# A change to a kernel

A Trainium2 kernel in raw Bass for eight cores. Each change is traced through the code before it is run; then its result is given, and at the end why.

## The inputs

From the reference program:

~~~python
D_MODEL = 1024
BATCH = 1
SEQ = 16384
DEPTH = 1
HEAD_DIM = 64
ATTN_GROUPS = ((128, 1), (512, 4), (2048, 16))
HEADS_PER_GROUP = 4
N_ATTN_HEADS = HEADS_PER_GROUP * len(ATTN_GROUPS)
ATTN_WIDTH = N_ATTN_HEADS * HEAD_DIM
ATTN_OUT_WIDTH = HEADS_PER_GROUP * HEAD_DIM
POOL_WINDOWS = (2, 4, 8, 16)
POOL_GROUP_WIDTH = D_MODEL // 16
POOL_WIDTH = POOL_GROUP_WIDTH * len(POOL_WINDOWS)
N_BRANCHES = 2
IN_WIDTH = 3 * ATTN_WIDTH + POOL_WIDTH + N_BRANCHES * D_MODEL
FFN_HIDDEN = -(-8 * D_MODEL // (3 * 256)) * 256
ROPE_THETA = 10000.0
EPS = 1e-6
NEG_INF = -1e30
kernel_name = "hybrid_dilated_attn_pool_gated_swiglu"
def setup_inputs(seed: int = 0) -> dict:
    key = jax.random.key(seed)
    ks = jax.random.split(key, 13)
    f32 = jnp.float32
    def w(k, shape, fan_in):
        return jax.random.normal(k, shape, f32) * (fan_in ** -0.5)
    def gain(k, n):
        return 1.0 + 0.1 * jax.random.normal(k, (DEPTH, n), f32)
    return {
        "x": jax.random.normal(ks[0], (BATCH, SEQ, D_MODEL), f32),
        "g_pre_mix": gain(ks[1], D_MODEL),
        "w_in": w(ks[2], (DEPTH, D_MODEL, IN_WIDTH), D_MODEL),
        "w_pool_mix": w(ks[3], (DEPTH, len(POOL_WINDOWS), POOL_GROUP_WIDTH, POOL_GROUP_WIDTH), POOL_GROUP_WIDTH),
        "pool_scale": gain(ks[4], POOL_WIDTH),
        "w_proj_attn": w(ks[5], (DEPTH, ATTN_OUT_WIDTH, D_MODEL), ATTN_OUT_WIDTH),
        "w_proj_pool": w(ks[6], (DEPTH, POOL_WIDTH, D_MODEL), POOL_WIDTH),
        "w_out": w(ks[7], (DEPTH, D_MODEL, D_MODEL), D_MODEL),
        "g_post_mix": gain(ks[8], D_MODEL),
        "g_pre_ffn": gain(ks[9], D_MODEL),
        "w_gate_up": w(ks[10], (DEPTH, D_MODEL, 2 * FFN_HIDDEN), D_MODEL),
        "w_down": w(ks[11], (DEPTH, FFN_HIDDEN, D_MODEL), FFN_HIDDEN),
        "g_post_ffn": gain(ks[12], D_MODEL),
    }
~~~

## The kernel

This version passes the check below. Parts that the changes do not touch are left out, as marked.

~~~python
import numpy as np
import concourse.bass as bass
import concourse.mybir as mybir
from concourse.bass_utils import run_bass_kernel_spmd
F32 = mybir.dt.float32
BF16 = mybir.dt.bfloat16
AF = mybir.ActivationFunctionType
ALU = mybir.AluOpType
NCORES = 8
S = 16384
D = 1024
T = S // NCORES
NT = T // 128
HT = 2048
FF = 2816
NJ = FF // 128
EPS = 1e-6
KB = 1024
DEBUG_TAPS = False
class Ev:
    __slots__ = ("sem", "val")
    def __init__(self, sem, val):
        self.sem = sem
        self.val = val
class Eng:
    def __init__(self, name):
        self.name = name
        self.ops = []
        self.meta = []
        self.sem = None
        self.count = 0
        self.seen = {}
    def wait(self, *evs):
        for ev in evs:
            if ev is None:
                continue
            if isinstance(ev, (list, tuple)):
                self.wait(*ev)
                continue
            key = id(ev.sem)
            if self.seen.get(key, 0) >= ev.val:
                continue
            self.seen[key] = ev.val
            sem, val = ev.sem, ev.val
            self.meta.append(("wait", id(sem), val))
            self.ops.append(lambda e, sem=sem, val=val: e.wait_ge(sem, val))
    def op(self, fn, waits=(), signal=True):
        self.wait(*waits)
        if signal:
            self.count += 1
            sem, val = self.sem, self.count
            self.meta.append(("inc", id(sem), 1))
            self.ops.append(lambda e, fn=fn, sem=sem: fn(e).then_inc(sem, 1))
            return Ev(sem, val)
        self.ops.append(lambda e, fn=fn: fn(e))
        return None
    def last(self):
        return Ev(self.sem, self.count) if self.count else None
    def dma(self, out, in_, dsem, waits=(), **kw):
        self.wait(*waits)
        dsem.count += 16
        sem = dsem.sem
        self.meta.append(("inc", id(sem), 16))
        self.ops.append(lambda e, out=out, in_=in_, sem=sem, kw=kw: e.dma_start(out=out, in_=in_, **kw).then_inc(sem, 16))
        return Ev(sem, dsem.count)
class DSem:
    def __init__(self, sem):
        self.sem = sem
        self.count = 0
class Prog:
# ... lines 71 to 83 left out
    def new_sem(self, name):
        cm = self.nc.semaphore(name)
        h = cm.__enter__()
        self._ctx.append(cm)
        return h
    def dsem(self, name):
        return DSem(self.new_sem(name))
    def sb(self, name, shape, dtype, off):
        esz = 2 if dtype == BF16 else 4
        n = 1
        for s_ in shape[1:]:
            n *= s_
        assert off % 32 == 0, (name, off)
        assert off + n * esz <= ARENA_BYTES, (name, off, n * esz)
        self.nsb += 1
        return self.nc.alloc_sbuf_tensor_at("%s_%d" % (name, self.nsb), list(shape), dtype, offset=ARENA_BASE + off)
    def barrier(self):
        evs = [e.last() for e in self.cengs]
        for e in self.engs:
            e.wait(*evs)
# ... lines 104 to 130 left out
            def _(e):
                for f in self.pe.ops:
                    f(e)
            @block.scalar
            def _(e):
                for f in self.act.ops:
                    f(e)
            @block.vector
            def _(e):
                for f in self.dve.ops:
                    f(e)
            @block.gpsimd
            def _(e):
                for f in self.pool.ops:
                    f(e)
            @block.sync
            def _(e):
                for f in self.sp.ops:
                    f(e)
        for cm in reversed(self._ctx):
            cm.__exit__(None, None, None)
ARENA_BASE = 18432
ARENA_BYTES = 229376 - ARENA_BASE
class Ring:
    def __init__(self, items):
        self.items = list(items)
        self.free = [None] * len(self.items)
        self.i = 0
    def get(self):
        k = self.i % len(self.items)
        self.i += 1
        return k, self.items[k], self.free[k]
    def release(self, k, ev):
        self.free[k] = ev
def build_program(taps=(), stop_after=None):
    nc = bass.Bass("TRN2", target_bir_lowering=False)
    def din(name, shape, dt=F32):
        return nc.dram_tensor(name, list(shape), dt, kind="ExternalInput").ap()
# ... lines 169 to 173 left out
    wu_d = din("wu", [2, 128, 8, 128])
    wg_d = din("wg", [8, 128, 2, 8, 128])
    wmix_d = din("wmix", [4, 64, 64])
    wpa_d = din("wpa", [128, 2, D])
    wpp_d = din("wpp", [128, 2, D])
    wout_d = din("wout", [128, 8, D])
    wgu_d = din("wgu", [NJ, 128, 2, 8, 128])
    wdn_d = din("wdn", [128, NJ, D])
    cpk_d = din("cpk", [128, 52])
    gpost_d = din("gpost", [128, D])
    gfin_d = din("gfin", [128, D])
    cos_d = din("cost", [128, HT + T])
    sin_d = din("sint", [128, HT + T])
    ident_d = din("ident", [128, 128])
    rotm_d = din("rotm", [128, 128])
    masks_d = din("masks", [128, 3, 512])
    out_d = nc.dram_tensor("out", [T, D], F32, kind="ExternalOutput").ap()
    x1s_d = nc.dram_tensor("x1s", [T, D], F32, kind="Internal").ap()
    tap_d = {}
    for name, shape, dt in taps:
        tap_d[name] = nc.dram_tensor("tap_" + name, list(shape), dt, kind="ExternalOutput").ap()
    P = Prog(nc)
    pe, act, dve, pool, sp = P.pe, P.act, P.dve, P.pool, P.sp
    d_tap = P.dsem("d_tap")
    def tap(name, ap):
        if name not in tap_d:
            return
        P.barrier()
        nd = len(tap_d[name].shape)
        idx = tuple(slice(None) for _ in range(nd))
        evt = sp.dma(tap_d[name][idx], ap, d_tap)
        for e_ in P.engs:
            e_.wait(evt)
    def finish():
        P.barrier()
        P.run()
        pscm.__exit__(None, None, None)
        return nc
    pscm = nc.psum_tensor("ps", [128, 8, 512], F32)
    ps = pscm.__enter__()
    bank_free = [None] * 8
    o = 0
    def take(nbytes):
        nonlocal o
        r = o
        o += (nbytes + 63) // 64 * 64
        return r
    ident = P.sb("ident", [128, 128], BF16, take(256))
    rotm = P.sb("rotm", [128, 128], BF16, take(256))
# ... lines 223 to 235 left out
    R_HT = take(32 * KB)
    R_K = take(35328)
    R_Q = take(24 * KB)
    R_V = take(36480)
    R_W = take(24 * KB)
    R_WS = take(8 * KB)
    R_ST = take(17 * KB)
    R_ZT = take(8 * KB)
    R_YP = take(8 * KB)
    R_PT = take(4 * KB)
    R_END = o
    assert o + 4 * KB <= ARENA_BYTES, o
    hT = P.sb("hT", [128, 8, 2048], BF16, R_HT)
    kT = [P.sb("kT0", [128, 2, 2176], BF16, R_K),
          P.sb("kT1", [128, 2, 2560], BF16, R_K + 8704),
          P.sb("kT2", [128, 2, 4096], BF16, R_K + 8704 + 10240)]
    KOFF = [1920, 1536, 0]
    qT = P.sb("qT", [128, 6, 2048], BF16, R_Q)
    R_X = R_V + 8 * KB
    v_part = [(0, 16, P.sb("vA0", [128, 16, 4, 64], BF16, R_V)), (16, 48, P.sb("vA1", [128, 32, 4, 64], BF16, R_X)),
              (48, 69, P.sb("vA2", [128, 21, 4, 64], BF16, R_X + 16512))]
    def v_blk(blk):
        for lo, hi, t in v_part:
            if lo <= blk < hi:
                return t[:, blk - lo, :, :]
    d_c = P.dsem("d_const")
    ev_const = act.dma(cpk[:, :], cpk_d[:, :], d_c)
    act.wait(ev_const)
    ev_ms1 = dve.op(lambda e: e.memset(nhalf[:, :], -0.5))
    ev_ms3 = dve.op(lambda e: e.memset(onesb[:, :], 1.0))
    ev_ms4 = dve.op(lambda e: e.memset(wmixb[:, :, :], 0.0))
    pool.wait(ev_ms1)
    dve.wait(ev_const)
    wqk = P.sb("wqk", [128, 12, 8, 128], BF16, R_W)
    wvr = P.sb("wvr", [128, 3, 8, 256], BF16, R_YP)
    wu_t = [P.sb("wu%d" % i, [128, 8, 128], BF16, R_WS + i * 2 * KB) for i in range(2)]
    wld_ev = {}
    wld_sem = {}
    def wload(group, out, in_, waits=()):
        if group not in wld_sem:
            wld_sem[group] = P.dsem("d_w_" + group)
        wld_ev[group] = pool.dma(out, in_, wld_sem[group], waits=list(waits))
    def load_wk(g):
        for c in (6 + 2 * g, 7 + 2 * g):
            wload("wk%d" % g, wqk[:, c, :, :], wk_d[c - 6])
    def load_wv(g):
        wload("wv%d" % g, wvr[:, 2 - g, :, :], wv_d[g])
    def load_wq(g):
        for c in (2 * g, 2 * g + 1):
            wload("wq%d" % g, wqk[:, c, :, :], wq_d[c])
    wload("ident", ident[:, :], ident_d[:, :])
    pe.wait(wld_ev["ident"])
    ss_col = [0]
    rstd_mode = {"act": False}
    def rstd_chain(ev_ss, col):
        if rstd_mode["act"]:
            e1 = act.op(lambda e: e.activation(out=msA[:, col:col + 1], in_=ssA[:, col:col + 1], func=AF.Sqrt, scale=1.0 / D, bias=EPS), waits=[ev_ss])
            return dve.op(lambda e: e.reciprocal(out=rsA[:, col:col + 1], in_=msA[:, col:col + 1]), waits=[e1])
        e1 = pool.op(lambda e: e.tensor_scalar(out=msA[:, col:col + 1], in0=ssA[:, col:col + 1], scalar1=1.0 / D, scalar2=EPS,
                                               op0=ALU.mult, op1=ALU.add), waits=[ev_ss])
        e2 = pool.op(lambda e: e.tensor_tensor(out=rsA[:, col:col + 1], in0=msA[:, col:col + 1], in1=nhalf[:, :], op=ALU.pow), waits=[e1])
        return e2
    NXB = 10
# ... lines 299 to 304 left out
    def sq_accum(in_ap, col, waits, jl=None, st=None):
        jl = junks if jl is None else jl
        st = junk_st if st is None else st
        k = st["i"] % 2
        st["i"] += 1
        ev = act.op(lambda e: e.activation(out=jl[k][:, :], in_=in_ap, func=AF.Square, accum_out=ssA[:, col:col + 1]),
                    waits=list(waits) + [st["ev"][k]])
        st["ev"][k] = ev
        return ev
    d_x = [P.dsem("d_x%d" % i) for i in range(NXB + 4)]
    xst_free = [None] * (NXB + 4)
    xsb_free = [None, None, None]
    tr_ring = Ring([0, 1])
    hTh = P.sb("hTh", [128, 8, 2048], BF16, R_Q)
    NTH = HT // 128
    hTf = P.sb("hTf", [128, 8, 1024], F32, R_HT)
    xld, xcol, xss, xrs, xsc, hev = {}, {}, {}, {}, {}, {}
    def x_buf(i):
        n = i - NTH
        if n < 0:
            return i % NXB, xst[i % NXB][:, :].rearrange("p (a b) -> p a b", a=2)
        if 4 <= n < 8:
            return NXB + n - 4, hTf[:, 2 * (n - 4):2 * (n - 4) + 2, 512:1024]
        return n % 4, xst[n % 4][:, :].rearrange("p (a b) -> p a b", a=2)
    def x_load(i):
        xb, buf = x_buf(i)
        src = xh[i * 128:(i + 1) * 128, :] if i < NTH else xo[(i - NTH) * 128:(i - NTH + 1) * 128, :]
        xld[i] = sp.dma(buf, src.rearrange("p (a b) -> p a b", a=2), d_x[xb], waits=[xst_free[xb]])
    def t_sq(i):
        col = xcol[i] = ss_col[0] % 48
        ss_col[0] += 1
        jk = junk_st["i"] % 2
        junk_st["i"] += 1
        ev = act.op(lambda e: e.activation(out=junks[jk][:, :].rearrange("p (a b) -> p a b", a=2), in_=x_buf(i)[1], func=AF.Square,
                                           accum_out=ssA[:, col:col + 1]), waits=[xld[i], junk_st["ev"][jk]])
        junk_st["ev"][jk] = ev
        if i < NTH:
            xrs[i] = rstd_chain(ev, col)
        else:
            xss[i] = act.op(lambda e: e.activation(out=msA[:, col:col + 1], in_=ssA[:, col:col + 1], func=AF.Sqrt, scale=1.0 / D, bias=EPS), waits=[ev])
    def t_rc(i):
        col = xcol[i]
        xrs[i] = dve.op(lambda e: e.reciprocal(out=rsA[:, col:col + 1], in_=msA[:, col:col + 1]), waits=[xss[i]])
    def t_xs(i, on_act):
        xb, buf = x_buf(i)
        b3, col = i % 3, xcol[i]
        dst = xsb[b3][:, :].rearrange("p (a b) -> p a b", a=2)
        if on_act:
            ev = act.op(lambda e: e.activation(out=dst, in_=buf, func=AF.Copy, scale=rsA[:, col:col + 1]), waits=[xrs[i], xsb_free[b3]])
        else:
            ev = dve.op(lambda e: e.tensor_scalar(out=dst, in0=buf, scalar1=rsA[:, col:col + 1], scalar2=None, op0=ALU.mult),
                        waits=[xrs[i], xsb_free[b3]])
        xst_free[xb] = ev
        xsc[i] = ev
    def t_tr(i):
        b3 = i % 3
        k_, bank, fr = tr_ring.get()
        psb = ps[:, bank, :].bitcast(BF16).rearrange("p (k t) -> p k t", k=8)
        pe.wait(xsc[i], fr)
        for k in range(8):
            ev_tr = pe.op(lambda e, k=k: e.transpose(out=psb[:, k, :], in_=xsb[b3][:, k * 128:(k + 1) * 128], identity=ident[:, :]),
                          signal=(k == 7))
        xsb_free[b3] = ev_tr
        dst, c0 = (hTh, i * 128) if i < NTH else (hT, (i - NTH) * 128)
        ew = [xsc[t] for t in (range(6, NTH) if i < NTH + 8 else range(NTH + 4, NTH + 8))] if i >= NTH else []
        ev_ev = dve.op(lambda e: e.tensor_tensor(out=dst[:, :, c0:c0 + 128], in0=psb,
                                                 in1=gpre[:, :].unsqueeze(2).to_broadcast([128, 8, 128]), op=ALU.mult), waits=[ev_tr] + ew)
        tr_ring.release(k_, ev_ev)
        bank_free[bank] = ev_ev
        hev[i] = ev_ev
    pj_ring = Ring([2, 3, 4, 5, 6, 7])
    def proj_fm(wfn, rhsfn, n, extra_waits=()):
        k_, bank, fr = pj_ring.get()
        pe.wait(fr, bank_free[bank], *extra_waits)
        ev = None
        for k in range(8):
            ev = pe.op(lambda e, k=k: e.matmul(ps[:, bank, 0:n], lhsT=wfn(k), rhs=rhsfn(k), start=(k == 0), stop=(k == 7)),
                       signal=(k == 7))
        return k_, bank, ev
    RS = R_V + 8 * KB
# ... lines 385 to 391 left out
    cs_left = [0, 0]
    def load_tables(b, col0, nuse):
        assert cs_left[b] == 0
        cs_left[b] = nuse
        sp.dma(cs[b][0][:, :], cos_d[:, col0:col0 + 512], d_cs[b], waits=[cs_free[b]])
        return b, sp.dma(cs[b][1][:, :], sin_d[:, col0:col0 + 512], d_cs[b])
    DIL = (1, 4, 16)
    def q_dst(c, b):
        g = c // 2
        if g == 0:
            return qT[:, c, b * 512:(b + 1) * 512]
        n = 512 // DIL[g]
        return qT[:, c, :].rearrange("p (r L) -> p r L", r=DIL[g])[:, :, b * n:(b + 1) * n]
    def k_dst(g, pr, e0, n):
        if g == 0:
            return kT[0][:, pr, e0 - KOFF[0]:e0 - KOFF[0] + n]
        j0 = (e0 - KOFF[g]) // DIL[g]
        return kT[g][:, pr, :].rearrange("p (r L) -> p r L", r=DIL[g])[:, :, j0:j0 + n // DIL[g]]
    rope_state = {"pending": None, "u": 0, "qb_free": [None, None], "t1_free": [None, None], "t2_free": [None, None]}
    def rope_flush():
        pd = rope_state["pending"]
        rope_state["pending"] = None
        if pd is None:
            return
        (ub, n, g, bankA, kA, evA, ev_qb, csb, t0, ev_cs, dst) = pd
        kB, bankB, frB = pj_ring.get()
        ev_rot = pe.op(lambda e: e.matmul(ps[:, bankB, 0:n], lhsT=rotm[:, :], rhs=qb_t[ub][:, 0:n], start=True, stop=True),
                       waits=[ev_qb, frB, bank_free[bankB], wld_ev["rotm"]])
        rope_state["qb_free"][ub] = ev_rot
        ev_t1 = dve.op(lambda e: e.tensor_tensor(out=t1_t[ub][:, 0:n], in0=ps[:, bankA, 0:n], in1=cs[csb][0][:, t0:t0 + n], op=ALU.mult),
                       waits=[evA, ev_qb, ev_cs, rope_state["t1_free"][ub]])
        ev_t2 = dve.op(lambda e: e.tensor_tensor(out=t2_t[ub][:, 0:n], in0=ps[:, bankB, 0:n], in1=cs[csb][1][:, t0:t0 + n], op=ALU.mult),
                       waits=[ev_rot, rope_state["t2_free"][ub]])
        pj_ring.release(kA, ev_t1)
        bank_free[bankA] = ev_t1
        pj_ring.release(kB, ev_t2)
        bank_free[bankB] = ev_t2
        cs_free[csb] = ev_t2
        cs_left[csb] -= 1
        i0, i1 = t1_t[ub][:, 0:n], t2_t[ub][:, 0:n]
        if g:
            i0, i1 = (t.rearrange("p (j r) -> p r j", r=DIL[g]) for t in (i0, i1))
        ev_o = pool.op(lambda e: e.tensor_tensor(out=dst, in0=i0, in1=i1, op=ALU.add), waits=[ev_t1, ev_t2])
        rope_state["t1_free"][ub] = ev_o
        rope_state["t2_free"][ub] = ev_o
        rope_state["out"] = ev_o
    def rope_unit(chunk, src, n, g, tab, dst, waits, t0=0):
        u = rope_state["u"]
        rope_state["u"] += 1
        ub = u % 2
        k_, bank, ev = proj_fm(lambda k: wqk[:, chunk, k, :], lambda k: src[:, k, :], n, waits)
        ev_qb = act.op(lambda e: e.activation(out=qb_t[ub][:, 0:n], in_=ps[:, bank, 0:n], func=AF.Copy),
                       waits=[ev, rope_state["qb_free"][ub]])
        rope_flush()
        rope_state["pending"] = (ub, n, g, bank, k_, ev, ev_qb, tab[0], t0, tab[1], dst)
    def v_block(wv_tile, g, tok_ap_fn, blk, extra_waits=(), evac="act"):
        k_, bank, fr = pj_ring.get()
        pe.wait(fr, bank_free[bank], *extra_waits)
        ev = None
        for k in range(8):
            ev = pe.op(lambda e, k=k: e.matmul(ps[:, bank, 0:256], lhsT=tok_ap_fn(k), rhs=wv_tile[:, 2 - g, k, :], start=(k == 0), stop=(k == 7)),
                       signal=(k == 7))
        src = ps[:, bank, 0:256].rearrange("p (h d) -> p h d", h=4)
        if evac == "act":
            ev2 = act.op(lambda e: e.activation(out=v_blk(blk), in_=src, func=AF.Copy), waits=[ev])
        else:
            ev2 = dve.op(lambda e: e.tensor_copy(out=v_blk(blk), in_=src), waits=[ev])
        pj_ring.release(k_, ev2)
        bank_free[bank] = ev2
        return ev2
    def blk_idx(g, s_, m):
        if g == 0:
            return 48 if m == 0 else 31 + m
        if g == 1:
            return 49 + s_ if m == 0 else 16 + 4 * s_ + (m - 1)
        return 53 + s_ if m == 0 else s_
    def k_halo(tab, g, e0, n, t0=0):
        return [lambda pr=pr: rope_unit(6 + 2 * g + pr, hTh[:, :, e0:e0 + n], n, g, tab, k_dst(g, pr, e0, n),
                                        [wld_ev["wk%d" % g], [hev[t] for t in range(e0 // 128, (e0 + n) // 128)]], t0) for pr in range(2)]
    def v_halo(g, r, evac):
        v_block(wvr, g, lambda k: hTh[:, k, KOFF[g] + r:2048:DIL[g]], blk_idx(g, r, 0), extra_waits=[wld_ev["wv%d" % g]], evac=evac)
    for i in range(4):
        x_load(i)
    tab_h = [load_tables(0, 0, 2)]
    for i in range(4, NXB):
        x_load(i)
    tab_h.append(load_tables(1, 512, 2))
    wplan = {0: [lambda: load_wk(2)], 1: [lambda: wload("rotm", rotm[:, :], rotm_d[:, :])], 4: [lambda: load_wv(2)],
             8: [lambda: load_wk(1)], 10: [lambda: load_wk(0)], 12: [lambda: load_wv(1)], 14: [lambda: load_wv(0)],
             16: [lambda: load_wq(0)], 17: [lambda: load_wq(2)], 18: [lambda: load_wq(1)]}
    k2 = []
    for s_ in range(NTH + 3):
        if s_ < NTH:
            t_sq(s_)
        for f in wplan.get(s_, ()):
            f()
        if 0 <= s_ - 3:
            t_tr(s_ - 3)
            if s_ >= 7 and s_ % 4 == 3:
                k2 = k_halo(tab_h[s_ // 4 - 1], 2, 512 * (s_ // 4 - 1), 512)
            if k2:
                k2.pop(0)()
            elif s_ >= 9 and s_ % 4 == 1:
                rope_flush()
                if s_ == 9:
                    tab_h.append(load_tables(0, 1024, 2))
                if s_ == 13:
                    tab_h.append(load_tables(1, 1536, 6))
        i = s_ - 2
        if 0 <= i < NTH:
            t_xs(i, i % 3 == 0)
            if i + NXB < NTH:
                x_load(i + NXB)
            if 10 <= i < 14:
                x_load(NTH + i - 10)
    xst_free[NXB:] = [[xsc[t] for t in range(6, NTH)]] * 4
    for n in range(4, 8):
        x_load(NTH + n)
    k2 = k_halo(tab_h[3], 2, 1536, 512)
    k1 = k_halo(tab_h[3], 1, 1536, 512)
    k0 = k_halo(tab_h[3], 0, 1920, 128, 384)
    own = NTH
    own_k = [0]
    def own_tick():
        k = own_k[0]
        own_k[0] += 1
        if 0 <= k - 1 < NT:
            t_rc(own + k - 1)
        if 0 <= k - 3 < NT:
            t_tr(own + k - 3)
        if 0 <= k - 2 < NT:
            n = k - 2
            t_xs(own + n, True)
            if n < 4:
                x_load(own + n + 8)
            elif 8 <= n < 12:
                x_load(own + n + 4)
        if k < NT:
            t_sq(own + k)
    k2[0]()
    own_tick()
    k2[1]()
    for r in range(16):
        v_halo(2, r, "dve")
        if r == 1:
            rope_flush()
            tab_own = load_tables(0, HT, 12)
        if r % 3 == 2:
            own_tick()
        if r == 5:
            for c in range(2):
                wload("wu", wu_t[c][:, :, :], wu_d[c])
    k1[0]()
    own_tick()
    k1[1]()
    for r in range(4):
        v_halo(1, r, "dve")
        if r == 1:
            rope_flush()
    own_tick()
    for f in k0:
        f()
    v_halo(0, 0, "dve")
    own_tick()
    rope_flush()
    for c in range(2):
        k_, bank, ev = proj_fm(lambda k, c=c: wu_t[c][:, k, :], lambda k: hTh[:, k, 2032:2048], 16, [wld_ev["wu"]])
        ev2 = dve.op(lambda e, c=c, bank=bank: e.tensor_copy(out=uh[:, c, :], in_=ps[:, bank, 0:16]), waits=[ev])
        pj_ring.release(k_, ev2)
        bank_free[bank] = ev2
    ev_hTh = pe.last()
    pool.wait(ev_hTh)
    L = 2064
    LH = 1040
    Xc = [P.sb("X0", [128, L], F32, R_ST + 8256), P.sb("X1", [128, L], F32, R_ST)]
    Yc = [P.sb("Y0", [128, LH], F32, R_X + 8 * KB), P.sb("Y1", [128, LH], F32, R_ST + 8256)]
# ... lines 568 to 572 left out
    def u_unit(c, b):
        k_, bank, ev = proj_fm(lambda k: wu_t[c][:, k, :], lambda k: hT[:, k, b * 512:(b + 1) * 512], 512)
        ev2 = act.op(lambda e: e.activation(out=Xc[c][:, 16 + b * 512:16 + (b + 1) * 512], in_=ps[:, bank, 0:512], func=AF.Copy),
                     waits=[ev])
        pj_ring.release(k_, ev2)
        bank_free[bank] = ev2
        ev_X[c].append(ev2)
    wload("masks", masks[:, :, :], masks_d[:, :, :])
    for g in range(4):
        c, hf = g // 2, g % 2
        wload("wmix", wmixb[64 * hf:64 * hf + 64, c, 64 * hf:64 * hf + 64], wmix_d[g, :, :], waits=[ev_ms4])
    rope_ev = {}
    for b in range(4):
        tab = tab_own
        order = (6, 10, 7, 11, 8, 9, 0, 4, 1, 5, 2, 3) if b < 3 else (10, 4, 11, 5, 8, 2, 9, 3, 6, 0, 7, 1)
        for n, c in enumerate(order):
            g = c // 2 % 3
            dst = q_dst(c, b) if c < 6 else k_dst(g, c % 2, HT + b * 512, 512)
            rope_unit(c, hT[:, :, b * 512:(b + 1) * 512], 512, g, tab, dst,
                      [wld_ev["w%s%d" % ("q" if c < 6 else "k", g)], [hev[own + 4 * b + t] for t in range(4)]])
            rope_ev[order[n - 1]] = rope_state["out"]
            if n == 0 and b < 3:
                tab_own = load_tables((b + 1) % 2, HT + (b + 1) * 512, 12)
            if b < 2 and n % 2 == 1 and n < 10:
                own_tick()
            if b == 1 and n == 11:
                act.wait(pe.last())
                dve.wait(pe.last(), act.last())
                for c2 in range(2):
                    ev_X[c2].append(dve.op(lambda e, c2=c2: e.tensor_copy(out=Xc[c2][:, 0:16], in_=uh[:, c2, :])))
            if b > 1 and n % 3 == 2:
                u_unit(b - 2, n // 3)
    assert own_k[0] == NT + 3
    rope_flush()
    rope_ev[order[-1]] = rope_state["out"]
    ev_qk = pe.last()
    ev_rope = [ev_qk, dve.last(), pool.last()]
    def window_half(eng, c, hh):
        Y, Z, X, t0 = Yc[c], Zc[c], Xc[c], 1024 * hh
        n = 4 if c else 2
        st = {}
        def y1():
            st[0] = eng.op(lambda e: e.tensor_tensor(out=Y[:, 1:LH], in0=X[:, t0 + 1:t0 + LH], in1=X[:, t0:t0 + LH - 1], op=ALU.add),
                           waits=ev_X[c] + [ev_z0 if c else None, ev_wz[c]])
        def z1():
            p0 = 0 if c else 64
            st[1] = eng.op(lambda e: e.tensor_tensor(out=Z[p0:128, 3:LH], in0=Y[p0:128, 3:LH], in1=Y[p0:128, 1:LH - 2], op=ALU.add), waits=[st[0]])
        def y2():
            st[2] = eng.op(lambda e: e.tensor_tensor(out=Y[:, 7:LH], in0=Z[:, 7:LH], in1=Z[:, 3:LH - 4], op=ALU.add), waits=[st[1]])
        def z2():
            st[3] = eng.op(lambda e: e.tensor_tensor(out=Z[64:128, 15:LH], in0=Y[64:128, 15:LH], in1=Y[64:128, 7:LH - 8], op=ALU.add), waits=[st[2]])
        def mean(p0):
            S = Z if p0 else Y
            p1 = p0 + 64
            ev = dve.op(lambda e: e.scalar_tensor_tensor(out=zT[p0:p1, c, t0:t0 + 1024], in0=S[p0:p1, 16:LH], scalar=invw[p0:p1, c:c + 1],
                                                         in1=X[p0:p1, t0 + 16:t0 + LH], op0=ALU.mult, op1=ALU.subtract), waits=[st[n - 1]])
            if hh == 0:
                ev = dve.op(lambda e: e.tensor_tensor(out=S[p0:p1, 16:32], in0=S[p0:p1, 16:32], in1=invc[p0:p1, c, :], op=ALU.mult), waits=[ev])
                ev = dve.op(lambda e: e.tensor_tensor(out=zT[p0:p1, c, 0:16], in0=S[p0:p1, 16:32], in1=X[p0:p1, 16:32], op=ALU.subtract), waits=[ev])
            ev_wz[c] = ev
        return [y1, z1, y2, z2][:n], [lambda: mean(0), lambda: mean(64)]
    ev_z0 = []
    ev_wz = [None, None]
    def v_own(g, s_, m, evac="act"):
        if g == 0:
            cols = slice((m - 1) * 128, m * 128)
        elif g == 1:
            cols = slice(512 * (m - 1) + s_, 512 * m, 4)
        else:
            cols = slice(s_, 2048, 16)
        v_block(wvr, g, lambda k: hT[:, k, cols], blk_idx(g, s_, m), evac=evac)
    def pool_mix(c, b):
        k_, bank, fr = pj_ring.get()
        ev = pe.op(lambda e: e.matmul(ps[:, bank, 0:512], lhsT=wmixb[:, c, :], rhs=zT[:, c, b * 512:(b + 1) * 512], start=True, stop=True),
                   waits=[fr, bank_free[bank], wld_ev["wmix"], ev_wz[c]])
        ev2 = act.op(lambda e: e.activation(out=ypool[:, c, b * 512:(b + 1) * 512], in_=ps[:, bank, 0:512], func=AF.Copy,
                                            scale=pscale[:, c:c + 1]), waits=[ev])
        pj_ring.release(k_, ev2)
        bank_free[bank] = ev2
    acc = P.sb("acc", [128, 2, 2, 2048], F32, R_W)
    PT = [P.sb("PT%d" % i, [128, 2, 512], BF16, off) for i, off in enumerate((R_END, R_END + 2 * KB, R_X + 6 * KB, R_YP))]
    pt_free = [None] * 4
    def pt_slot(u):
        return u % 3 if u < 18 or u % 3 < 2 else 3
    s_ring = Ring([(0, 1), (2, 3)])
    o_ring = Ring([4, 5])
    pj_ring = Ring([6, 7])
    dve.wait(wld_ev["masks"])
    def kcol(g, s_, slot, prev):
        m = 0 if prev else 1
        if g == 0:
            kb = 4 * s_ + slot + m
            return slice(kb * 128, (kb + 1) * 128), blk_idx(0, 0, kb)
        if g == 1:
            return slice(s_ * 640 + 128 * (slot + m), s_ * 640 + 128 * (slot + m + 1)), blk_idx(1, s_, slot + m)
        r = 4 * s_ + slot
        return slice(r * 256 + 128 * m, r * 256 + 128 * (m + 1)), blk_idx(2, r, m)
    def att_scores(u):
        g, s_, half, pr = units[u]
        ks, (b0, b1), frS = s_ring.get()
        pe.wait(frS, bank_free[b0], bank_free[b1], rope_ev[2 * g + pr], rope_ev[6 + 2 * g + pr])
        for sl in range(2):
            slot = 2 * half + sl
# ... lines 676 to 683 left out
        k3 = pt_slot(u)
        ev_e = act.op(lambda e: e.activation(out=PT[k3][:, :, :], in_=ps[:, b0:b0 + 2, :], func=AF.Exp, scale=0.125), waits=[ev, pt_free[k3]])
        s_ring.release(ks, ev_e)
        bank_free[b0] = ev_e
# ... lines 688 to 691 left out
    def att_apply(u):
        g, s_, half, pr = units[u]
        k3 = pt_slot(u)
        ko, bank, frO = o_ring.get()
# ... lines 696 to 720 left out
        if g == 2:
            ev2 = act.op(lambda e: e.activation(out=dst, in_=src, func=AF.Copy), waits=[ev])
            acc0[0] = ev2
        else:
            ev2 = dve.op(lambda e: e.tensor_tensor(out=dst, in0=src, in1=dst, op=ALU.add), waits=[ev, acc0[0]])
            if g == 0 and half:
                acc_ev[(pr, s_)] = ev2
# ... lines 728 to 736 left out
    def norm_inv(b):
        tok = slice(b * 512, (b + 1) * 512)
        ev_ln = act.op(lambda e: e.activation(out=acc[:, 1, :, tok], in_=acc[:, 1, :, tok], func=AF.Ln), waits=[acc_ev[(0, b)], acc_ev[(1, b)]])
        norm_ev[b] = act.op(lambda e: e.activation(out=acc[:, 1, :, tok], in_=acc[:, 1, :, tok], func=AF.Exp, scale=-1.0), waits=[ev_ln])
    def norm_mul(b):
        tok = slice(b * 512, (b + 1) * 512)
        ev_oT[b] = dve.op(lambda e: e.tensor_tensor(out=oT2[:, :, tok], in0=acc[:, 0, :, tok], in1=acc[:, 1, :, tok], op=ALU.mult),
                          waits=[norm_ev[b], acc_ev[(0, b)], acc_ev[(1, b)], ev_q2])
# ... lines 745 to 884 left out
    def pair_ap(pr_):
        return ps[:, pr_[0]:pr_[0] + 2, :].rearrange("p a b -> p (a b)")
    x1_store_ev = {}
    h2_ev = {}
    def wout_stage1(i):
        b = i % 4
        ev_x = sp.dma(xin[b][:, :], xo[i * 128:(i + 1) * 128, :], d_xi[b], waits=[xin_free[b]] + ev_merge)
        kp, pr_, frp = pair_ring.get()
        pe.wait(frp, bank_free[pr_[0]], bank_free[pr_[1]], ev_wo, ev_mT[i // 4])
        ev = None
        for hf in range(2):
            for k in range(8):
                ev = pe.op(lambda e, k=k, hf=hf, pr_=pr_: e.matmul(ps[:, pr_[0] + hf, :], lhsT=mT[:, k, i * 128:(i + 1) * 128], rhs=wout[:, k, hf * 512:(hf + 1) * 512],
                                                                  start=(k == 0), stop=(k == 7)), signal=(k == 7 and hf == 1))
        return (i, b, kp, pr_, ev, ev_x)
    def norm_part(pr_, ev_mm, col, gvec, ev_g, b):
        yap = pair_ap(pr_)
        ev_sq = sq_accum(yap, col, [ev_mm], junks2, junk_st2)
        ev_rs = rstd_chain(ev_sq, col)
        ev_t = dve.op(lambda e: e.scalar_tensor_tensor(out=tb[b][:, :], in0=yap, scalar=rsA[:, col:col + 1], in1=gvec[:, :], op0=ALU.mult, op1=ALU.mult),
                      waits=[ev_rs, tb_free[b], ev_g])
        return ev_t
    def add_part(ev_t, xres, ev_xres, outbuf, out_free, b):
        ev_o = pool.op(lambda e: e.tensor_tensor(out=outbuf[:, :], in0=tb[b][:, :], in1=xres[:, :], op=ALU.add), waits=[ev_t, ev_xres, out_free])
        tb_free[b] = ev_o
        return ev_o
    def norm_res(pr_, ev_mm, col, gvec, ev_g, xres, ev_xres, outbuf, out_free, b):
        ev_t = norm_part(pr_, ev_mm, col, gvec, ev_g, b)
        ev_o = add_part(ev_t, xres, ev_xres, outbuf, out_free, b)
        return ev_t, ev_o
    def wout_stage2a(st):
        (i, b, kp, pr_, ev_mm, ev_x) = st
        col = ss_col[0] % 48
        ss_col[0] += 1
        ev_t = norm_part(pr_, ev_mm, col, gpost, ev_gp, i % 3)
        pair_ring.release(kp, ev_t)
        bank_free[pr_[0]] = ev_t
        bank_free[pr_[1]] = ev_t
        return (i, b, ev_t, ev_x)
    def wout_stage2add(st):
        (i, b, ev_t, ev_x) = st
        xb = i % 3
        ev_o = add_part(ev_t, xin[b], ev_x, x1b[xb], x1b_free[xb], i % 3)
        xin_free[b] = ev_o
        ev_st = sp.dma(x1s_d[i * 128:(i + 1) * 128, :], x1b[xb][:, :], d_x1o[xb], waits=[ev_o])
        x1_store_ev[i] = ev_st
        return (i, xb, ev_o, ev_st)
    def wout_stage2b1(st):
        (i, b, ev_o, ev_st) = st
        col2 = ss_col[0] % 48
        ss_col[0] += 1
        ev_sq = sq_accum(x1b[b][:, :], col2, [ev_o], junks2, junk_st2)
        ev_rs = rstd_chain(ev_sq, col2)
        return (i, b, ev_st, col2, ev_rs)
    def wout_stage2b2(st):
        (i, b, ev_st, col2, ev_rs) = st
        b2 = i % 2
        ev_xs = dve.op(lambda e: e.tensor_scalar(out=xs2[b2][:, :], in0=x1b[b][:, :], scalar1=rsA[:, col2:col2 + 1], scalar2=None, op0=ALU.mult),
                       waits=[ev_rs, xs2_free[b2]])
        x1b_free[b] = [ev_xs, ev_st]
        return (i, b2, ev_xs)
    def wout_stage2tr(st):
        (i, b2, ev_xs) = st
        k_, bank, fr = tr_ring2.get()
# ... lines 949 to 1000 left out
    def issue_gu(idx):
        hf, j = loads[idx]
        b = idx % 3
        ld_ev[idx] = pool.dma(wgu[b][:, :, :, :], wgu_d[j], d_gu[b], waits=[gu_free[b], ev_wout])
    ld_ev[0], ld_ev[1] = boot_ev
    def last_tile(pr_, evh, xres, ev_x, b):
        c0 = ss_col[0] % 46
# ... lines 1008 to 1024 left out
    def wgu_buf(idx):
        return wgu_boot[idx] if idx < 2 else wgu[idx % 3]
    ev_ff = [None, None]
    for hf in range(2):
        for j in range(NJ):
# ... lines 1030 to 1036 left out
            for b in range(2):
# ... lines 1038 to 1050 left out
                if hf == 0 and fu <= 6:
# ... lines 1052 to 1055 left out
                    if fu == 5:
                        obuf_free = [x1b_free[0], x1b_free[1]]
                es = act.op(lambda e, ub=ub, ba=ba: e.activation(out=sa[ub][:, :], in_=ps[:, ba, :], func=AF.Silu), waits=[e1, sa_free[ub]])
                ef = dve.op(lambda e, ub=ub, bb=bb, j=j, b=b: e.tensor_tensor(out=ffT[:, j, b * 512:(b + 1) * 512], in0=ps[:, bb, :], in1=sa[ub][:, :], op=ALU.mult),
                            waits=[es, e2])
# ... lines 1061 to 1067 left out
        for il in range(8):
# ... lines 1069 to 1093 left out
            out_evs.append(ev_out)
        dve.wait(pe.last())
    for e_ in P.engs:
        e_.wait(*out_evs[-4:])
# ... lines 1098 to 1100 left out
def _rope_tables():
# ... lines 1102 to 1110 left out
    C = np.ascontiguousarray(cos[:, i].T)
    Sn = np.ascontiguousarray((sin[:, i] * sgn[None, :]).T)
    return C, Sn
_PROG_CACHE = {}
def _host_inputs(x, g_pre_mix, w_in, w_pool_mix, pool_scale, w_proj_attn, w_proj_pool, w_out,
# ... lines 1116 to 1119 left out
    def chunks(wcols, n):
        nc_ = wcols.shape[1] // n
        return np.ascontiguousarray(wcols.reshape(8, 128, nc_, n).transpose(2, 1, 0, 3))
    wq = chunks(w_in[:, 0:768], 128)
    wk = chunks(w_in[:, 768:1536], 128)
    wv = chunks(w_in[:, 1536:2304], 256)
    wu = chunks(w_in[:, 2304:2560], 128)
# ... lines 1127 to 1138 left out
    def fm(g):
        return np.ascontiguousarray(np.asarray(g, f).reshape(8, 128).T)
# ... lines 1141 to 1148 left out
    C, Sn = _rope_tables()
    ident = np.eye(128, dtype=f)
    rotm = np.zeros((128, 128), f)
# ... lines 1152 to 1157 left out
    mP = (kk >= qq).astype(f)
    common = dict(wq=wq, wk=wk, wv=wv, wu=wu, wg=wg, wmix=wmix, wpa=wpa, wpp=wpp, wout=wout, wgu=wgu, wdn=wdn,
                  gpost=gpost, gfin=gfin, ident=ident, rotm=rotm)
    in_maps = []
    for c in range(NCORES):
        mH = mP if c > 0 else np.zeros_like(mP)
        masks = np.stack([np.concatenate([mC, mC, m0, m1], axis=1) for m0, m1 in ((mP, mP), (mH, mP), (mH, mH))], axis=1)
        xo = x[c * T:(c + 1) * T]
        xh_ = x[c * T - HT:c * T] if c > 0 else np.zeros((HT, D), f)
        tpos = np.arange(16, dtype=f) + c * T
        cnt = np.minimum(tpos[None, :] + 1.0, wpart[:, None])
        invc = np.ascontiguousarray((1.0 / cnt).astype(f).reshape(2, 128, 16).transpose(1, 0, 2))
        m = dict(common)
        m.update(xh=np.ascontiguousarray(xh_), xo=np.ascontiguousarray(xo), masks=masks, cpk=np.concatenate([gpre, gffn, pscale, invw, invc.reshape(128, 32)], axis=1),
                 cost=np.ascontiguousarray(C[:, c * T:c * T + HT + T]), sint=np.ascontiguousarray(Sn[:, c * T:c * T + HT + T]))
        in_maps.append(m)
    return in_maps
def kernel(x, g_pre_mix, w_in, w_pool_mix, pool_scale, w_proj_attn, w_proj_pool, w_out,
           g_post_mix, g_pre_ffn, w_gate_up, w_down, g_post_ffn):
    in_maps = _host_inputs(x, g_pre_mix, w_in, w_pool_mix, pool_scale, w_proj_attn, w_proj_pool, w_out,
                           g_post_mix, g_pre_ffn, w_gate_up, w_down, g_post_ffn)
    nc = build_program()
    res = run_bass_kernel_spmd(nc, in_maps, core_ids=list(range(NCORES)))
    out = np.concatenate([np.asarray(r["out"], np.float32) for r in res.results], axis=0)
    return out.reshape(1, S, D)
~~~

## The check

Each version is built for the chip and then run in the instruction-level simulator with its race detector on. The run must end, and the outputs must be finite and agree with the reference within bounds. A version can fail by a data race, a semaphore race, a deadlock, NaN or inf, wrong values, a read of memory that it has not written, or a refusal by the build. The simulator fills memory that was never written with NaN and refuses most reads of bytes that still belong to an earlier tile.

## Change 1, to the kernel above

~~~diff
--- before.py
+++ after.py
@@ -182,8 +182,8 @@
     cpk_d = din("cpk", [128, 52])
     gpost_d = din("gpost", [128, D])
     gfin_d = din("gfin", [128, D])
-    cos_d = din("cost", [128, HT + T])
-    sin_d = din("sint", [128, HT + T])
+    cos_d = din("cost", [128, HT + T + 512])
+    sin_d = din("sint", [128, HT + T + 512])
     ident_d = din("ident", [128, 128])
     rotm_d = din("rotm", [128, 128])
     masks_d = din("masks", [128, 3, 512])
@@ -260,7 +260,6 @@
                 return t[:, blk - lo, :, :]
     d_c = P.dsem("d_const")
     ev_const = act.dma(cpk[:, :], cpk_d[:, :], d_c)
-    act.wait(ev_const)
     ev_ms1 = dve.op(lambda e: e.memset(nhalf[:, :], -0.5))
     ev_ms3 = dve.op(lambda e: e.memset(onesb[:, :], 1.0))
     ev_ms4 = dve.op(lambda e: e.memset(wmixb[:, :, :], 0.0))
@@ -315,7 +314,10 @@
     xst_free = [None] * (NXB + 4)
     xsb_free = [None, None, None]
     tr_ring = Ring([0, 1])
-    hTh = P.sb("hTh", [128, 8, 2048], BF16, R_Q)
+    hTs = P.sb("hTs", [128, 8, 1024], BF16, R_Q)
+    hTc = P.sb("hTc", [128, 8, 512], BF16, R_Q + 16 * KB)
+    str_pe = {}
+    ev_hc = {}
     NTH = HT // 128
     hTf = P.sb("hTf", [128, 8, 1024], F32, R_HT)
     xld, xcol, xss, xrs, xsc, hev = {}, {}, {}, {}, {}, {}
@@ -365,13 +367,19 @@
             ev_tr = pe.op(lambda e, k=k: e.transpose(out=psb[:, k, :], in_=xsb[b3][:, k * 128:(k + 1) * 128], identity=ident[:, :]),
                           signal=(k == 7))
         xsb_free[b3] = ev_tr
-        dst, c0 = (hTh, i * 128) if i < NTH else (hT, (i - NTH) * 128)
-        ew = [xsc[t] for t in (range(6, NTH) if i < NTH + 8 else range(NTH + 4, NTH + 8))] if i >= NTH else []
+        dst, c0 = (hTs, i % 8 * 128) if i < NTH else (hT, (i - NTH) * 128)
+        if i >= NTH:
+            ew = [xsc[t] for t in (range(6, NTH) if i < NTH + 8 else range(NTH + 4, NTH + 8))]
+        else:
+            ew = [str_pe.get(i - 8), str_pe.get(("k", i // 4 - 2)), ev_hc.get(i - 8)]
         ev_ev = dve.op(lambda e: e.tensor_tensor(out=dst[:, :, c0:c0 + 128], in0=psb,
                                                  in1=gpre[:, :].unsqueeze(2).to_broadcast([128, 8, 128]), op=ALU.mult), waits=[ev_tr] + ew)
         tr_ring.release(k_, ev_ev)
         bank_free[bank] = ev_ev
         hev[i] = ev_ev
+    def t_hc(i):
+        c0 = i % 8 * 128
+        ev_hc[i] = act.op(lambda e: e.activation(out=hTc[:, :, i:512:16], in_=hTs[:, :, c0 + 96:c0 + 128], func=AF.Copy), waits=[hev[i]])
     pj_ring = Ring([2, 3, 4, 5, 6, 7])
     def proj_fm(wfn, rhsfn, n, extra_waits=()):
         k_, bank, fr = pj_ring.get()
@@ -429,7 +437,9 @@
         cs_free[csb] = ev_t2
         cs_left[csb] -= 1
         i0, i1 = t1_t[ub][:, 0:n], t2_t[ub][:, 0:n]
-        if g:
+        if g < 0:
+            i0, i1 = (t.rearrange("p (r j) -> p r j", r=4) for t in (i0, i1))
+        elif g:
             i0, i1 = (t.rearrange("p (j r) -> p r j", r=DIL[g]) for t in (i0, i1))
         ev_o = pool.op(lambda e: e.tensor_tensor(out=dst, in0=i0, in1=i1, op=ALU.add), waits=[ev_t1, ev_t2])
         rope_state["t1_free"][ub] = ev_o
@@ -465,51 +475,20 @@
         if g == 1:
             return 49 + s_ if m == 0 else 16 + 4 * s_ + (m - 1)
         return 53 + s_ if m == 0 else s_
-    def k_halo(tab, g, e0, n, t0=0):
-        return [lambda pr=pr: rope_unit(6 + 2 * g + pr, hTh[:, :, e0:e0 + n], n, g, tab, k_dst(g, pr, e0, n),
-                                        [wld_ev["wk%d" % g], [hev[t] for t in range(e0 // 128, (e0 + n) // 128)]], t0) for pr in range(2)]
+    def k_stream(q, pr):
+        c0 = q % 2 * 512
+        dst = kT[2][:, pr, :].rearrange("p (r L) -> p r L", r=16)[:, 4 * q:4 * q + 4, 0:128]
+        rope_unit(10 + pr, hTs[:, :, c0:c0 + 512], 512, -1, tab_h[q], dst, [wld_ev["wk2"], [hev[t] for t in range(4 * q, 4 * q + 4)]])
+        str_pe[("k", q)] = pe.last()
+    def v_stream(r):
+        c0 = r % 8 * 128
+        v_block(wvr, 2, lambda k: hTs[:, k, c0:c0 + 128], blk_idx(2, r, 0), extra_waits=[wld_ev["wv2"], hev[r]], evac="act" if r % 4 == 0 else "dve")
+        str_pe[r] = pe.last()
+    def k_halo(g, pr):
+        n = 512 if g else 128
+        rope_unit(6 + 2 * g + pr, hTc[:, :, 512 - n:512], n, g, tab_n, k_dst(g, pr, HT - n, n), [wld_ev["wk%d" % g], ev_hc[NTH - 1]], 512 - n)
     def v_halo(g, r, evac):
-        v_block(wvr, g, lambda k: hTh[:, k, KOFF[g] + r:2048:DIL[g]], blk_idx(g, r, 0), extra_waits=[wld_ev["wv%d" % g]], evac=evac)
-    for i in range(4):
-        x_load(i)
-    tab_h = [load_tables(0, 0, 2)]
-    for i in range(4, NXB):
-        x_load(i)
-    tab_h.append(load_tables(1, 512, 2))
-    wplan = {0: [lambda: load_wk(2)], 1: [lambda: wload("rotm", rotm[:, :], rotm_d[:, :])], 4: [lambda: load_wv(2)],
-             8: [lambda: load_wk(1)], 10: [lambda: load_wk(0)], 12: [lambda: load_wv(1)], 14: [lambda: load_wv(0)],
-             16: [lambda: load_wq(0)], 17: [lambda: load_wq(2)], 18: [lambda: load_wq(1)]}
-    k2 = []
-    for s_ in range(NTH + 3):
-        if s_ < NTH:
-            t_sq(s_)
-        for f in wplan.get(s_, ()):
-            f()
-        if 0 <= s_ - 3:
-            t_tr(s_ - 3)
-            if s_ >= 7 and s_ % 4 == 3:
-                k2 = k_halo(tab_h[s_ // 4 - 1], 2, 512 * (s_ // 4 - 1), 512)
-            if k2:
-                k2.pop(0)()
-            elif s_ >= 9 and s_ % 4 == 1:
-                rope_flush()
-                if s_ == 9:
-                    tab_h.append(load_tables(0, 1024, 2))
-                if s_ == 13:
-                    tab_h.append(load_tables(1, 1536, 6))
-        i = s_ - 2
-        if 0 <= i < NTH:
-            t_xs(i, i % 3 == 0)
-            if i + NXB < NTH:
-                x_load(i + NXB)
-            if 10 <= i < 14:
-                x_load(NTH + i - 10)
-    xst_free[NXB:] = [[xsc[t] for t in range(6, NTH)]] * 4
-    for n in range(4, 8):
-        x_load(NTH + n)
-    k2 = k_halo(tab_h[3], 2, 1536, 512)
-    k1 = k_halo(tab_h[3], 1, 1536, 512)
-    k0 = k_halo(tab_h[3], 0, 1920, 128, 384)
+        v_block(wvr, g, lambda k: hTc[:, k, KOFF[g] - 1536 + r:512:DIL[g]], blk_idx(g, r, 0), extra_waits=[wld_ev["wv%d" % g], ev_hc[NTH - 1]], evac=evac)
     own = NTH
     own_k = [0]
     def own_tick():
@@ -521,41 +500,68 @@
             t_tr(own + k - 3)
         if 0 <= k - 2 < NT:
             n = k - 2
-            t_xs(own + n, True)
+            t_xs(own + n, n % 2 == 0 or n > 5)
             if n < 4:
                 x_load(own + n + 8)
             elif 8 <= n < 12:
                 x_load(own + n + 4)
         if k < NT:
             t_sq(own + k)
-    k2[0]()
-    own_tick()
-    k2[1]()
-    for r in range(16):
-        v_halo(2, r, "dve")
-        if r == 1:
+    for i in range(6):
+        x_load(i)
+    tab_h = [load_tables(0, 0, 2)]
+    for i in range(6, NXB):
+        x_load(i)
+    tab_h.append(load_tables(1, 512, 2))
+    wplan = {0: [lambda: load_wk(2)], 1: [lambda: wload("rotm", rotm[:, :], rotm_d[:, :])], 2: [lambda: load_wv(2)],
+             9: [lambda: load_wk(1)], 11: [lambda: load_wv(1)], 13: [lambda: load_wk(0)], 15: [lambda: load_wv(0)],
+             17: [lambda: load_wq(2)], 18: [lambda: load_wq(1)], 19: [lambda: load_wq(0)], 22: [lambda: [wload("wu", wu_t[c][:, :, :], wu_d[c]) for c in range(2)]]}
+    for s_ in range(NTH + 9):
+        if s_ < NTH:
+            t_sq(s_)
+        for f in wplan.get(s_, ()):
+            f()
+        i = s_ - 2
+        if 0 <= i < NTH:
+            t_xs(i, i % 2 == 0)
+            if i + NXB < NTH:
+                x_load(i + NXB)
+            if 10 <= i < 14:
+                x_load(NTH + i - 10)
+        if i == NTH - 1:
+            xst_free[NXB:] = [[xsc[t] for t in range(6, NTH)]] * 4
+            for n in range(4, 8):
+                x_load(NTH + n)
+        if 0 <= s_ - 3 < NTH:
+            t_tr(s_ - 3)
+        if 0 <= s_ - 4 < NTH:
+            t_hc(s_ - 4)
+        if 0 <= s_ - 6 < NTH:
+            v_stream(s_ - 6)
+        if 7 <= s_ < 21 and s_ % 4 in (3, 0):
+            k_stream((s_ - 7) // 4, (s_ + 1) % 4)
+        if s_ >= 9 and s_ % 4 == 1 and s_ <= 21:
             rope_flush()
-            tab_own = load_tables(0, HT, 12)
-        if r % 3 == 2:
+            if s_ <= 13:
+                tab_h.append(load_tables((s_ - 9) // 4, 1024 + 128 * (s_ - 9), 2))
+            elif s_ == 17:
+                tab_n = load_tables(0, HT + T, 4)
+            else:
+                tab_own = load_tables(1, HT, 12)
+        if s_ in (21, 22):
+            k_halo(1, s_ - 21)
+        if s_ in (23, 24):
+            for r in (2 * s_ - 46, 2 * s_ - 45):
+                v_halo(1, r, "dve")
+            rope_flush()
+        if s_ >= NTH:
             own_tick()
-        if r == 5:
-            for c in range(2):
-                wload("wu", wu_t[c][:, :, :], wu_d[c])
-    k1[0]()
-    own_tick()
-    k1[1]()
-    for r in range(4):
-        v_halo(1, r, "dve")
-        if r == 1:
-            rope_flush()
-    own_tick()
-    for f in k0:
-        f()
+    for pr in range(2):
+        k_halo(0, pr)
     v_halo(0, 0, "dve")
-    own_tick()
     rope_flush()
     for c in range(2):
-        k_, bank, ev = proj_fm(lambda k, c=c: wu_t[c][:, k, :], lambda k: hTh[:, k, 2032:2048], 16, [wld_ev["wu"]])
+        k_, bank, ev = proj_fm(lambda k, c=c: wu_t[c][:, k, :], lambda k: hTc[:, k, 496:512], 16, [wld_ev["wu"]])
         ev2 = dve.op(lambda e, c=c, bank=bank: e.tensor_copy(out=uh[:, c, :], in_=ps[:, bank, 0:16]), waits=[ev])
         pj_ring.release(k_, ev2)
         bank_free[bank] = ev2
@@ -584,7 +590,7 @@
     rope_ev = {}
     for b in range(4):
         tab = tab_own
-        order = (6, 10, 7, 11, 8, 9, 0, 4, 1, 5, 2, 3) if b < 3 else (10, 4, 11, 5, 8, 2, 9, 3, 6, 0, 7, 1)
+        order = (10, 11, 8, 9, 6, 7, 4, 5, 2, 3, 0, 1) if b < 3 else (10, 4, 11, 5, 8, 2, 9, 3, 6, 0, 7, 1)
         for n, c in enumerate(order):
             g = c // 2 % 3
             dst = q_dst(c, b) if c < 6 else k_dst(g, c % 2, HT + b * 512, 512)
@@ -592,7 +598,7 @@
                       [wld_ev["w%s%d" % ("q" if c < 6 else "k", g)], [hev[own + 4 * b + t] for t in range(4)]])
             rope_ev[order[n - 1]] = rope_state["out"]
             if n == 0 and b < 3:
-                tab_own = load_tables((b + 1) % 2, HT + (b + 1) * 512, 12)
+                tab_own = load_tables(b % 2, HT + (b + 1) * 512, 12)
             if b < 2 and n % 2 == 1 and n < 10:
                 own_tick()
             if b == 1 and n == 11:
@@ -606,7 +612,7 @@
     rope_flush()
     rope_ev[order[-1]] = rope_state["out"]
     ev_qk = pe.last()
-    ev_rope = [ev_qk, dve.last(), pool.last()]
+    ev_rope = [ev_qk, dve.last(), pool.last(), ev_const]
     def window_half(eng, c, hh):
         Y, Z, X, t0 = Yc[c], Zc[c], Xc[c], 1024 * hh
         n = 4 if c else 2
@@ -1164,12 +1170,15 @@
         masks = np.stack([np.concatenate([mC, mC, m0, m1], axis=1) for m0, m1 in ((mP, mP), (mH, mP), (mH, mH))], axis=1)
         xo = x[c * T:(c + 1) * T]
         xh_ = x[c * T - HT:c * T] if c > 0 else np.zeros((HT, D), f)
+        xh_ = xh_.reshape(128, 16, D).transpose(1, 0, 2).reshape(HT, D)
+        tab = [t[:, c * T:c * T + HT + T] for t in (C, Sn)]
+        tab = [np.concatenate([t[:, :HT].reshape(128, 128, 16).transpose(0, 2, 1).reshape(128, HT), t[:, HT:], t[:, 1536:HT]], axis=1) for t in tab]
         tpos = np.arange(16, dtype=f) + c * T
         cnt = np.minimum(tpos[None, :] + 1.0, wpart[:, None])
         invc = np.ascontiguousarray((1.0 / cnt).astype(f).reshape(2, 128, 16).transpose(1, 0, 2))
         m = dict(common)
         m.update(xh=np.ascontiguousarray(xh_), xo=np.ascontiguousarray(xo), masks=masks, cpk=np.concatenate([gpre, gffn, pscale, invw, invc.reshape(128, 32)], axis=1),
-                 cost=np.ascontiguousarray(C[:, c * T:c * T + HT + T]), sint=np.ascontiguousarray(Sn[:, c * T:c * T + HT + T]))
+                 cost=np.ascontiguousarray(tab[0]), sint=np.ascontiguousarray(tab[1]))
         in_maps.append(m)
     return in_maps
 def kernel(x, g_pre_mix, w_in, w_pool_mix, pool_scale, w_proj_attn, w_proj_pool, w_out,
~~~

### Trace

**Step 1. The hunks, in order.**
- `cos_d`, `sin_d`: 4096 to 4608 columns.
- `act.wait(ev_const)` removed; `ev_const` later joins `ev_rope`.
- `hTh` (32 KiB at `R_Q`) becomes `hTs` (16 KiB) and `hTc` (8 KiB at `R_Q + 16 KB`); `str_pe` and `ev_hc` are new.
- `t_tr`: halo tiles go to slot `i % 8`, with WAR waits.
- `t_hc`: ACT gathers 32 columns per tile into `hTc`.
- `rope_flush`: a branch for `g < 0`.
- `k_stream`, `v_stream`, `k_halo`, `v_halo` replace the old readers.
- `own_tick`: own tiles 1, 3 and 5 are scaled on DVE.
- The streaming loop runs 25 trips, with new load and table points.
- The own loop: new `order` for b < 3; table buffer `b % 2`.
- Host: `xh` and its tables permuted, with natural columns 1536..2047 appended.

**Step 2. Tables and shapes.** The host pieces have 2048 + 2048 + 512 = 4608 columns, equal to the declaration. `load_tables(0, HT + T, 4)` reads 4096..4607, the appended part. In bounds.

**Step 3. Does ACT read `cpk` before it lands?** The printed ACT reader is `scale=pscale[...]` in `pool_mix`. It waits on the matmul, which waits `ev_wz[c]`, a DVE event after `dve.wait(ev_const)`. The streaming ACT ops read `ssA`, `rsA`, x, `hTs` and `ps`. The retained DVE wait closes this chain; it covers the `gpre` reads too.

**Step 4. Bytes of the new buffers.** `hTs` takes 8·1024·2 = 16384 and `hTc` 8·512·2 = 8192, together 24576, exactly `R_Q`. The old tile spilled 8 KiB into `R_V`; that is gone. `qT` overlays both. Its pool writes follow `pool.wait(ev_hTh)`, and PE's last halo reads come after waits on `ev_hc[NTH - 1]`, so the ACT reads of `hTs` are ordered too.

**Step 5. Permutation.** `reshape(128,16,D).transpose(1,0,2)` puts old token 16j+r at row 128r+j. Tile r therefore holds residue r. `v_stream(r)` writes `blk_idx(2, r, 0)` = 53+r, the block that the old stride-16 slice filled. `k_stream(q)` views 512 columns as `p (r j)`, r=4, j=128, and writes residues 4q..4q+3, L positions 0:128: both are [128,4,128]. The tables get [p, r, j] by `transpose(0, 2, 1)`. The pairing agrees. The value g = -1 is used only in the new branch, so `DIL[-1]` is never taken.

**Step 6. The natural tail.** Columns 96..127 of tile i are tokens 16j+i with j ≥ 96, and `i:512:16` puts them at t-1536; source and target both have 32 elements per k. For g=1 `k_halo` uses n=512, `t0`=0, e0=1536. For g=0 it uses n=128, `hTc[384:512]`, `t0`=384, e0=1920. `v_halo` starts at r with step 4, or at 384, 128 tokens each. `uh` reads 496:512, tokens 2032..2047. All sixteen residues are written before use: `t_hc(15)` comes at trip 19, and the readers at trip 21 and later wait on it.

**Step 7. Slot reuse in `hTs`.** Tile 8 goes to slot 0 at trip 11. Its waits are `str_pe[0]` (set at trip 6), `("k", 0)` (trips 7 and 8, the last value covering both) and `ev_hc[0]` (trip 4). Tile 12 at trip 15: `str_pe[4]` at 10, `("k",1)` at 11 and 12, `ev_hc[4]` at 8. Tile 15 at trip 18: `str_pe[7]` at 13, the same key, `ev_hc[7]` at 11. Every `get` finds its key. Could `k_stream` precede its tiles? `k_stream(0)` at trip 7 needs `hev[3]`, set at 6; `k_stream(3)` at 19 needs `hev[15]`, set at 18. Both exist.

**Step 8. Table buffers.** Trips 7 and 8 use buffer 0 and the flush at 9 makes `cs_left[0]` 0; 1024 is loaded. At 13 buffer 1 is empty; 1536 is loaded. At 17 buffer 0 gets `tab_n` with 4 uses, and at 21 buffer 1 gets `tab_own` with 12. Two g=1 and two g=0 units empty buffer 0 before own b=0, n=0 loads `0 % 2` = 0. At b=1 the n=0 unit flushes the twelfth use of buffer 1; then buffer 1 is loaded. At b=2 it is buffer 0. The assert holds each time. The cosine DMA waits `cs_free`, SP issues the sine DMA behind that wait, and the event is the full 32 more, so no partial count satisfies it.

**Step 9. x and xsb order.** `t_xs(i)` now precedes `t_tr(i-1)`. It needs the transpose of i-3, emitted at trip i, while `t_xs(i)` runs at i+2. The own tiles continue this: own 0 is scaled at trip 18 in slot 1, and tile 13 was transposed at 16. Own loads 0..3 are emitted after `t_xs(10..13)`, and own 4..7 at trip 17, when all of `xsc[6..15]` exists; `t_sq(own+4)` comes at 20. Own tiles 1, 3 and 5 on DVE wait `xrs` from the DVE reciprocal through its semaphore, as a same-engine read needs.

**Step 10. Tick count.** Trips 16..24 give 9, b=0 and b=1 give 5 each: 19 = NT+3. After 9 ticks own tiles 0..5 are transposed, enough for b=0; after 14 tiles up to 10, enough for b=1; after 19 all.

**Step 11. Overlay by `Xc` at b=1, n=11.** ACT waits `pe.last()`. PE waited every `xsc`, the DVE-made ones included, so old x readers are done. DVE waits PE and ACT as well.

**Step 12. Early V writes.** Blocks 53..68 are now written while halo x buffers 4..9 live. Block 53 starts at `R_X` + 16512 + 2560. The placement of `xst` is left out (lines 299 to 304), as are the rope scratch addresses. The waits on `xsc[6..15]` before writing `hT` suggest that the halo-only x buffers lie in `R_HT`. No printed line shows an overlap; this stays a residual risk.

**Step 13. PSUM, closures, deadlock.** `v_stream` takes banks from `pj_ring` and waits `fr` and `bank_free`; transposes keep 0 and 1. In the rope path DVE's `t1` waits `ev_qb`, so ACT and DVE do not meet in a bank. The deferred lambdas capture per-call `c0`, `g`, `bank`. Every wait names an event already emitted, so in-order queues cannot form a cycle. `wu` at trip 22 is waited by `wld_ev["wu"]` at both increments. ACT's bf16 strided copy is SBUF to SBUF, legal.

**Step 14. The new `order`.** At b=3 all twelve `rope_ev` entries are set again, the last after the final flush, so attention waits on complete K and Q.

**Step 15. Weighing.** No fault was found. The riskiest new access is DVE overwriting an `hTs` slot read by PE and ACT; `ew = [str_pe.get(i - 8), str_pe.get(("k", i // 4 - 2)), ev_hc.get(i - 8)]` closes it. What remains is the unseen `xst` placement. The forecast is a pass.

Verdict before the run: it passes the check (chance of passing: 87 in 100).

### Result

The version passed the check.

## Why change 1 passed

A near version failed with a data race:

~~~text
PsumBankConflict: PSUM bank conflict (core 0): DVE READ(ps) and the earlier PE WRITE(ps) both use PSUM bank 5, partitions 0-31, and nothing orders them: the earlier instruction is PE instruction #433 and engine DVE is only synchronized with PE instructions through #425.
Prior Instruction I-639 :  PE Matmult out=[dt.float32@ps_set+2560:[[4096, 128], [1, 128]]] in=[dt.bfloat16@hTc_40_82_set+3968:[[4096, 128], [1, 128]], dt.bfloat16@wqk_20_62_set+7040:[[12288, 128], [1, 128]]] start_tensor_calc=False stop_tensor_calc=True tile_size=(128, 128) tile_position=(0, 0)  update:S[p_tensor]++1
[cut]
~~~

From that version to this one:

~~~diff
--- before.py
+++ after.py
@@ -554,4 +554,5 @@
             for r in (2 * s_ - 46, 2 * s_ - 45):
                 v_halo(1, r, "dve")
+            rope_flush()
         if s_ >= NTH:
             own_tick()
~~~

The weakest place is a rope unit left pending. `proj_fm` has taken a bank, but `pj_ring.release(kA, ev_t1)` runs only in `rope_flush`. Until then `Ring.get` hands that bank out again after six calls with an old free event.

The streams make 32 calls (16 `v_stream`, 8 `k_stream`, 8 rotations). `k_halo(1, 0)` is call 32 counted from 0, and `k_halo(1, 1)` is call 33, bank 5. The flush inside it takes bank 6, and the four `v_halo(1, r)` take 7, 2, 3 and 4. Without the added line, `k_halo(0, 0)` is call 39: bank 5 again. Its matmuls are emitted before the flush whose `ev_t1` reads bank 5.

The message fits. `ps_set+2560` is bank 5, `hTc` +3968 is k=7 with column 384, and `wqk` +7040 is chunk 6 with k=7. PE #433 is thus the last matmul of `k_halo(0, 0)`, eight after #425. The DVE instruction is not named, but `ev_t1` follows from the code.

The added `rope_flush()` runs at trip 23 after two `v_halo` calls. It emits `ev_t1` and releases bank 5 before `v_halo(1, 3)` takes it. The original kernel flushed at `if r == 1:`. The rule comes from the code's ring and the message. The PSUM page also warns of same-bank collisions. The near version on a chip: not run; likely wrong K values as well.

The trace in hindsight. The forecast was right. The recounts hold: 24576 bytes, 4608 columns, 19 ticks, the trips of step 7, and 2560 bytes to block 53.

The deciding risk was never tested, though. Step 13 stops at "`v_stream` takes banks from `pj_ring` and waits `fr` and `bank_free`". Both events are old ones while a rope unit is pending, so that wait alone does not protect its bank. Counting the calls between each rope unit and its flush was missing. Step 15 names the `hTs` slots as the riskiest access, whereas the near run failed on bank 5.

Step 12 rested on the left-out `xst` placement and a guess that it lies in `R_HT`. The pass settles that doubt for the simulator only.

To carry over. When a change reorders units that share a PSUM ring and defer their release, count the `get` calls, rotations included, between each unit's `get` and its flush. With six banks, the flush must be emitted before the sixth later call.
